# A change to a kernel

A Trainium2 kernel in Tile. Each change is traced through the code before it is run; then its result is given, and at the end why.

## The inputs

From the reference program:

~~~python
D_MODEL = 1024
BATCH = 1
SEQ = 512
DEPTH = 2
CTX_LEN = 256
GRID_W = 64
N_EVEN = (DEPTH + 1) // 2
N_ODD = DEPTH // 2
EPS = 1e-6
MLA_HEADS = 8
QK_NOPE = 64
QK_ROPE = 32
QK_HEAD = QK_NOPE + QK_ROPE
V_HEAD = 64
Q_LORA = 384
KV_LORA = 256
ROPE_BASE = 10000.0
Q_BLOCK = 128
FNET_GROUPS = 4
FNET_GROUP_W = 128
FNET_W = FNET_GROUPS * FNET_GROUP_W
CONF_GROUPS = 4
CONF_W = 512
CONF_WIDTH = 31
SC_W = 512
SC_WIDTH = 3
D_FF = -(-8 * D_MODEL // (3 * 256)) * 256
EVEN_KV_END = Q_LORA + KV_LORA + QK_ROPE
EVEN_IN = EVEN_KV_END + FNET_W
EVEN_MIX = MLA_HEADS * V_HEAD + FNET_W
ODD_IN = 2 * CONF_W + 3 * SC_W
ODD_MIX = CONF_W + SC_W
kernel_name = 'hybrid_mla_fnet_conformer_shortconv_dit'
_drawn_inputs = setup_inputs
def setup_inputs(seed: int = 0) -> dict:
    key = jax.random.key(seed)
    keys = iter(jax.random.split(key, 40))
    def normal(shape, scale):
        return jax.random.normal(next(keys), shape, jnp.float32) * scale
    def gain(shape):
        return 1.0 + 0.05 * jax.random.normal(next(keys), shape, jnp.float32)
    E, O, L, D = N_EVEN, N_ODD, DEPTH, D_MODEL
    return {
        'x': normal((BATCH, SEQ, D), 1.0),
        'c': normal((BATCH, D), 1.0),
        'ctx': normal((BATCH, CTX_LEN, D), 1.0),
        'c_ctx': normal((D,), 1.0),
        'ada_w': normal((L, D, 6 * D), 0.5 * D ** -0.5),
        'ada_b': normal((L, 6 * D), 0.02),
        'norm1_g': gain((L, D)),
        'norm2_g': gain((L, D)),
        'ffn_w1': normal((L, D, D_FF), D ** -0.5),
        'ffn_w3': normal((L, D, D_FF), D ** -0.5),
        'ffn_w2': normal((L, D_FF, D), D_FF ** -0.5),
        'a_w_in': normal((E, D, EVEN_IN), D ** -0.5),
        'a_q_ln_g': gain((E, Q_LORA)),
        'a_kv_ln_g': gain((E, KV_LORA)),
        'a_w_uq': normal((E, Q_LORA, MLA_HEADS, QK_HEAD), Q_LORA ** -0.5),
        'a_w_uk': normal((E, KV_LORA, MLA_HEADS, QK_NOPE), KV_LORA ** -0.5),
        'a_w_uv': normal((E, KV_LORA, MLA_HEADS, V_HEAD), KV_LORA ** -0.5),
        'a_q_norm_g': gain((E, QK_HEAD)),
        'a_k_norm_g': gain((E, QK_HEAD)),
        'a_w_out': normal((E, EVEN_MIX, D), EVEN_MIX ** -0.5),
        'b_w_in': normal((O, D, ODD_IN), D ** -0.5),
        'b_conf_dw': normal((O, CONF_WIDTH, CONF_W), CONF_WIDTH ** -0.5),
        'b_conf_dw_b': normal((O, CONF_W), 0.02),
        'b_conf_ln_g': gain((O, CONF_W)),
        'b_conf_ln_b': normal((O, CONF_W), 0.02),
        'b_sc_dw': normal((O, SC_WIDTH, SC_W), SC_WIDTH ** -0.5),
        'b_w_out': normal((O, ODD_MIX, D), ODD_MIX ** -0.5),
    }
def setup_inputs(seed=0):
    import zlib
    import numpy as np
    out = dict(_drawn_inputs(seed))
    spreads = {}
    factors = {'ctx': 7.054,
     'c_ctx': 2.785,
     'a_q_ln_g': 8.0,
     'a_kv_ln_g': 8.0,
     'a_w_uq': 3.09,
     'a_w_uk': 3.393,
     'a_q_norm_g': 8.0,
     'a_k_norm_g': 8.0,
     'b_conf_dw_b': 8.0,
     'b_conf_ln_g': 49.45,
     'b_conf_ln_b': 122.67,
     'norm2_g': 5.574}
    for name, (base, spread) in spreads.items():
        noise = np.random.default_rng([zlib.crc32(name.encode()), seed]).standard_normal(out[name].shape)
        drawn = base * np.exp(spread * noise) if base else spread * noise
        out[name] = jnp.asarray(drawn.astype(out[name].dtype))
    for name, factor in factors.items():
        out[name] = (out[name] * factor).astype(out[name].dtype)
    return out
~~~

## The kernel

This version passes the check below. Parts that the changes do not touch are left out, as marked.

~~~python
from contextlib import ExitStack
import numpy as np
import concourse.bass as bass
import concourse.tile as tile
from concourse import mybir
from concourse._compat import with_exitstack
F32 = mybir.dt.float32
F32R = mybir.dt.float32r
BF16 = mybir.dt.bfloat16
AF = mybir.ActivationFunctionType
ALU = mybir.AluOpType
AX = mybir.AxisListType
PSUM = bass.MemoryType.PSUM
P = 128
D = 1024
KT = 8
S = 512
HS = 256
CT = 256
NK = CT + S
NH = 8
DH = 96
FF = 22
EPS = 1e-6
NPIN = 1
WU = (2, 0, 8, 9)
DR, CQK = 7, (4, 6, 7)
# ... lines 28 to 33 stand in the diff
ODD_ORDER = "s0 s1 m0 s2 m1 v0 row tk tc tq"
END_ORDER = "p1 p2 O n0 O n1 n2 O O O"
OA = 4
MIX_ORDER = "G0 G3 G2 C0 G1 C2 C3 C1"
SA0, SA1, SC, PU, RB, TB, AB = 1, 20, 15, 6, 3, 5, 2
W2CHUNKS = ((0, 8), (8, 8), (16, 6))
# ... lines 40 to 46 stand in the diff
    ("ada_b", 96), ("norm1", 16), ("norm2", 16), ("qln", 3), ("kvln", 2), ("qg", 1), ("kg", 1),
    ("dw", 124), ("dwb", 4), ("lng", 4), ("lnb", 4), ("scdw", 12),
):
    _VEC[_n] = (_off, _w)
    _off += _w
NVEC = _off
@with_exitstack
def tile_dit(
    ctx: ExitStack, tc: tile.TileContext,
    xT, ctxT, cc, ada, vecs, rows, rope, ident_in, dft128, dft,
    w_in0, w_cq, w_uq, w_uk, w_uv, w_out0, w_in1, w_out1, w1, w3, w13, w2, out,
):
    nc = tc.nc
    V, A, G, T = nc.vector, nc.scalar, nc.gpsimd, nc.tensor
    const = ctx.enter_context(tc.tile_pool(name="const", bufs=1))
    units = ctx.enter_context(tc.tile_pool(name="units", bufs=3))
    big = ctx.enter_context(tc.tile_pool(name="big", bufs=1))
    tmp = ctx.enter_context(tc.tile_pool(name="tmp", bufs=4))
    sm = ctx.enter_context(tc.tile_pool(name="sm", bufs=4))
    pp = ctx.enter_context(tc.tile_pool(name="pp", bufs=8, space=PSUM))
    uid = [0]
    def nm(base):
        uid[0] += 1
        return f"{base}_{uid[0]}"
    def ps(shape=(P, S)):
        return pp.tile([P, S], F32, tag="ps", name=nm("ps"))
    def t2k(n=S):
        return tmp.tile([P, n], F32, tag="t", bufs=TB, name=nm("t"))
    def slot(i, shape, dt=F32):
        return big.tile(shape, dt, tag=f"S{i}", name=nm(f"s{i}"))
    def f32(ap):
        return ap.bitcast(F32)
    def split(hi, lo, src, eng=None):
        A.copy(hi, src)
        (eng or V).tensor_sub(lo, src, f32(hi))
    def hilo():
        return (units.tile([P, D], F32R, tag="whi", bufs=UB, name=nm("whi")),
                units.tile([P, D], F32R, tag="wlo", bufs=UB, name=nm("wlo")))
    def unit(src, n, lo_eng=None, parts=P):
        raw = units.tile([P, D], F32, tag="wraw", bufs=RB, name=nm("wraw"))
        hi, lo = hilo()
        nc.sync.dma_start(raw[:, :n], src)
        split(hi[:, :n], lo[:, :n], raw[:, :n], lo_eng)
        return hi, lo
    def raw_unit(src, n):
        raw = units.tile([P, D], F32, tag="wraw", bufs=RB, name=nm("wraw"))
        nc.sync.dma_start(raw[:, :n], src)
        return raw
# ... lines 95 to 106 left out
    scb = const.tile([P, D], F32, name="scb")
    crow = units.tile([P, D], F32, tag="ada", bufs=AB, name="crow")
    nc.sync.dma_start(crow[0:1, :], cc[0:1, :])
    A.activation(crow[0:1, :], crow[0:1, :], AF.Silu)
    X = [const.tile([P, S], F32, name=f"x{k}") for k in range(KT)]
    for k in range(KT):
# ... lines 113 to 120 left out
    def rsqrt_small(dst, src, n):
        G.tensor_tensor(dst, src, nhalf.to_broadcast([P, n]), ALU.pow)
    def ada_tile(dst, idx, src, scv, raw=None, pin=False):
        if raw is None:
            raw = units.tile([P, D], F32, tag="ada", bufs=AB, name=nm("ada"))
            nc.sync.dma_start(raw, src)
        i = V.tensor_tensor_reduce(raw, raw, scv, 1.0, vc("ada_b", idx), ALU.mult, ALU.add, accum_out=dst)
# ... lines 128 to 130 left out
        if c % 2 and (c < 16 or 24 <= c < 40):
            g = vc("norm1", l * 8 + c // 2) if c < 16 else vc("norm2", l * 8 + (c - 24) // 2)
            A.activation(dst, dst, AF.Identity, scale=g, bias=g)
    mods = {}
    def ada_jobs(l, key, base, n, pin=True):
        m = const.tile([P, n], F32, name=f"m_{l}_{key}")
        mods[l, key] = m
        return [lambda j=j: ada_tile(m[:, j:j + 1], l * 48 + base + j, ada[l * 48 + base + j], scb, pin=pin)
# ... lines 139 to 144 left out
    def pump(n):
        for _ in range(min(n, len(bg))):
            bg.pop(0)()
    def rstd_1(stat_mms, n, count):
        nt = n // P
        st = ps()
        for t in range(nt):
            stat_mms(st[:, 2 * t:2 * t + 2], t)
        ms = sm.tile([P, 4], F32, tag="ms", name=nm("ms"))
        V.tensor_scalar(ms[:, :nt], st[:, 0:2 * nt:2], 1.0 / count, EPS, ALU.mult, ALU.add)
        r = sm.tile([P, 4], F32, tag="r", name=nm("r"))
# ... lines 156 to 164 left out
    def rb_copy(b, n):
        rb = tmp.tile([P, HS], F32, tag="rb", bufs=2, name=nm("rb"))
        A.copy(rb[:, :n], b[:, :n])
        return rb
    def norm_tile(xk, rb, gp, sh, hi, lo, full=None):
        n = xk.shape[-1]
        t = t2k()
        V.scalar_tensor_tensor(t[:, :n], xk, gp, rb, ALU.mult, ALU.mult)
        if full is not None:
            A.activation(full, t[:, :n], AF.Identity, bias=sh)
            split(hi, lo, full)
            return
        A.activation(hi, t[:, :n], AF.Identity, bias=sh)
        V.scalar_tensor_tensor(lo, t[:, :n], sh, f32(hi), ALU.add, ALU.subtract)
# ... lines 179 to 183 left out
    HALF = ((0, HS), (HS, S))
    class Norm:
        def __init__(self, sq, m, full=None):
            self.sq, self.m, self.dg, self.h, self.full, self.fslots = sq, m, {}, None, None, full
        def s1(self, i):
            a, b = HALF[i]
            self.dg[i] = rstd_1(acc_stats(accs[self.sq][:, a:b]), HS, D)
        def s2(self, i):
            if self.h is None:
                self.h = alloc_h()
                if self.fslots is not None:
                    self.full = [slot(i, [P, 4, S]) for i in self.fslots]
            self.rb = rb_copy(rstd_2(self.dg[i], HS), HS)
            self.tiles(i, 0, NK2)
        def s3(self, i):
            self.tiles(i, NK2, KT)
        def tiles(self, i, k0, k1):
            hh, hl = self.h
            a, b = HALF[i]
            for k in range(k0, k1):
                full = None if self.full is None else self.full[k // 4][:, k % 4, a:b]
                norm_tile(X[k][:, a:b], self.rb, scale_col(self.m)(k), shift_col(self.m)(k), hh(k, a, b), hl(k, a, b), full)
    delayed = []
    def later(n, fn):
        delayed.append([n, fn])
# ... lines 209 to 217 left out
    def residual(m, psum, gcol, a, b, sq):
        V.scalar_tensor_tensor(X[m][:, a:b], psum, gcol, X[m][:, a:b], ALU.mult, ALU.add)
        if sq is None:
            return
        if m == 0:
            accs[sq] = tmp.tile([P, S], F32, tag="acc", bufs=1, name=nm("acc"))
# ... lines 224 to 232 left out
    def warm(n, src):
        for _ in range(n):
            T.matmul(wps[:, :P], ones, src[:, :P], start=True, stop=True)
    acc0 = tmp.tile([P, S], F32, tag="acc", bufs=1, name="acc0")
    for k in range(KT):
        q = acc0 if k == 0 else t2k()
        tc.keep_in_program_order(A.activation(q, X[k], AF.Square))
        if k > 0:
            warm(WU[0] if k < KT - 1 else WU[1], X[k])
            V.tensor_add(acc0, acc0, q)
    for i in range(2):
        tc.keep_in_program_order(A.copy(scb[:, i * S:(i + 1) * S], cps[i]))
# ... lines 245 to 247 left out
    wkr = slot("6a", [P, KT, 2, 32], F32R)
    sccb = slot("6b", [P, D])
# ... lines 250 to 254 left out
    for k in range(KT):
        apair = slot((11, 12, 13)[k % 3], [P, 2, D])
        for s in range(2):
            nc.sync.dma_start(apair[:, s, :], ada[2 * k + s])
        raw = units.tile([P, D], F32, tag="wraw", bufs=RB, name=nm("wraw"))
        nc.sync.dma_start(raw[:, :800], w_in0[k])
        parts = ((wkv[k // 4][:, k % 4], raw[:, :256]), (wkr[:, k], raw[:, 256:288]), (wfn[k // 2][:, k % 2], raw[:, 288:800]))
        def hi_parts():
            for d, r in parts:
                A.copy(d[:, 0, :], r)
        def lo_parts():
            for d, r in parts:
                (G if d is parts[1][0] else V).tensor_sub(d[:, 1, :], r, f32(d[:, 0, :]))
# ... lines 268 to 271 left out
        if k == 0:
            r0 = rstd_1(acc_stats(acc0), S, D)
# ... lines 274 to 278 left out
            fn_ps = [ps() for _ in range(4)]
# ... lines 280 to 283 left out
        if k in CQK:
            cqw[len(cqw)] = unit(w_cq[len(cqw)], D)
        if k == 0:
            lo_parts()
            rb0 = tmp.tile([P, S], F32, tag="acc", bufs=1, name="rb0")
            A.copy(rb0, b)
        st, sp = k == 0, k == KT - 1
        for i in range(2):
            mm3(kv_ps[i], wkvt(k, 0, i), wkvt(k, 1, i), h_hi(k), h_lo(k), st, sp)
        mm3(kr_ps[:32], wkvt(k, 0, 2), wkvt(k, 1, 2), h_hi(k), h_lo(k), st, sp)
        for i in range(4):
            c = slice(i * P, (i + 1) * P)
            mm3(fn_ps[i], wfn[k // 2][:, k % 2, 0, c], wfn[k // 2][:, k % 2, 1, c], h_hi(k), h_lo(k), st, sp)
    kr = const.tile([P, 6, 32], F32, name="kr")
    def kr_tok(p, t0, nt):
        kT = t2k()
        A.copy(kT[:32, :nt * P], p[:32, :nt * P])
        o = ps()
        def piece(t):
            T.transpose(o[:, t * 32:(t + 1) * 32], kT[:32, t * P:(t + 1) * P], ident[:32, :32])
            if t == nt - 1:
                V.tensor_copy(kr[:, t0:t0 + nt, :].rearrange("p t c -> p (t c)"), o[:, :nt * 32])
        return [lambda t=t: piece(t) for t in range(nt)]
    drips = []
    def drip(n=1):
        for _ in range(min(n, len(drips))):
            drips.pop(0)()
# ... lines 311 to 313 left out
    r_kv = sm.tile([P, 6], F32, tag="r_kv", bufs=1, name="r_kv")
    r_q = sm.tile([P, 4], F32, tag="r_q", bufs=1, name="r_q")
    def evac_lat(psums, n, hi, lo, gname, r_dst, count):
        sqt = []
        for i, p in enumerate(psums):
# ... lines 319 to 322 left out
            else:
                sqt.append(q)
            g = vc(gname, i)
            A.activation(hi[i], p[:, :n], AF.Identity, scale=g)
            if lo is None:
                continue
            V.scalar_tensor_tensor(lo[i], p[:, :n], g, f32(hi[i]), ALU.mult, ALU.subtract)
        nt = n // P
        st = ps()
        def piece(t, i):
            T.matmul(st[:, 2 * t:2 * t + 2], sqt[i][:, t * P:(t + 1) * P], ones[:, 0:2],
                     start=(i == 0), stop=(i == len(sqt) - 1))
            if t == nt - 1 and i == len(sqt) - 1:
                ms = sm.tile([P, 4], F32, tag="ms", name=nm("ms"))
                V.tensor_scalar(ms[:, :nt], st[:, 0:2 * nt:2], 1.0 / count, EPS, ALU.mult, ALU.add)
# ... lines 338 to 342 left out
    for i in range(4):
        A.copy(xf[:, i, :], fn_ps[i])
# ... lines 345 to 370 left out
    A.activation(sccb, sccb, AF.Silu)
    cx = slot(13, [P, KT, CT])
# ... lines 373 to 375 left out
    def ctx_ada(k, s):
        def f():
            if k == 2:
                ada_tile(cm[:, 2 * k + s:2 * k + s + 1], 2 * k + s, ada[2 * k + s], sccb, pin=True)
                return
            if s == 0:
                cst["a"] = slot((11, 12, None, 14, 2, 3, 2, 3)[k], [P, 2, D])
                nc.sync.dma_start(cst["a"], ada[2 * k:2 * k + 2].rearrange("s p d -> p s d"))
            ada_tile(cm[:, 2 * k + s:2 * k + s + 1], 2 * k + s, None, sccb, cst["a"][:, s, :], pin=True)
        return f
    def ctx_sq(k):
        def f():
            if k == 0:
                cst["acc"] = tmp.tile([P, S], F32, tag="acc", bufs=1, name="cacc")
# ... lines 390 to 395 left out
    def ctx_s1():
        cst["dg"] = rstd_1(acc_stats(cst["acc"][:, :CT]), CT, D)
    def ctx_s2():
        cst["rb"] = rb_copy(rstd_2(cst["dg"], CT), CT)
    def ctx_h(k):
        def f():
            if k == 0:
                cst["h"] = [slot(i, [P, KT, CT], F32R) for i in (2, 3)]
# ... lines 404 to 407 left out
    def cq_unit(i):
        def f():
            wh, wl = cqw.get(i) or unit(w_cq[i], D)
            p = ps()
            for k in range(KT):
                c = slice(k * P, (k + 1) * P)
                mm3(p, wh[:, c], wl[:, c], h_hi(k), h_lo(k), k == 0, k == KT - 1)
                if i > 0 or k > DR:
                    drip()
            cq_ps.append(p)
        return f
    ada_c = [ctx_ada(k, s) for k in range(KT) for s in range(2)]
    csq = [ctx_sq(k) for k in range(KT)]
    cjobs = csq[:4] + ada_c[:4] + csq[4:] + ada_c[4:8] + [ctx_s1] + ada_c[8:12] + [ctx_s2] + ada_c[12:]
    cjobs += [ctx_h(k) for k in range(KT)]
# ... lines 423 to 428 left out
    def out_proj(w_src, nk, hi, lo, gcol, sq, nxt=None):
        ust = {}
        pm = 8 // nk
        def step(m, a, b, k0=0, k1=nk):
            def f():
                if m // pm not in ust:
                    ust[m // pm] = unit(w_src[m // pm], D)
# ... lines 436 to 439 left out
                for k in range(k0, k1):
                    c = slice(((m % pm) * nk + k) * P, ((m % pm) * nk + k + 1) * P)
                    mm3(p, wh[:, c], wl[:, c], hi(k, a, b), lo(k, a, b), k == 0, k == nk - 1)
# ... lines 443 to 445 left out
        if nxt is None:
# ... lines 447 to 449 left out
        steps = early + [step(m, 0, S, nk - 1 if m < len(early) else 0) for m in range(h)] + [step(m, 0, HS) for m in range(h, 8)]
        tail = [step(m, HS, S) for m in range(h, 8)]
        tail.insert(a2, lambda: nxt.s2(0))
        tail.insert(a1, lambda: nxt.s1(0))
        return steps + tail + [lambda: nxt.s3(0)]
# ... lines 455 to 457 left out
    def f_load():
        fst["cs"] = slot(8, [P, 4, 512])
        nc.sync.dma_start(fst["cs"], dft)
        fst["d"] = tmp.tile([P, HS], F32, tag="rb", bufs=2, name="dft128")
        nc.sync.dma_start(fst["d"], dft128)
        fst["fa"] = slot(0, [P, 2, 4, 256])
    def f_a(g, tt):
        def f():
            for t in (tt, tt + 1):
                p = ps()
                T.matmul(p[:, :256], xf[:, g, t * P:(t + 1) * P], fst["d"], start=True, stop=True)
                A.copy(fst["fa"][:, g % 2, t, :], p[:, :256])
                drip()
        return f
    def f_b(g, s):
        def f():
# ... lines 474 to 482 left out
            A.copy(q[:, :255], p[:, c])
            y = t2k()
            A.copy(y[:, 0:257:256], pc[:, 0:257:256])
            V.tensor_sub(y[:, 1:256], pc[:, 1:256], q[:, :255])
            V.tensor_add(y[:, 257:512][:, ::-1], pc[:, 1:256], q[:, :255])
            split(yf_h[:, g, :], yf_l[:, g, :], y)
        return f
    fsteps = [f_load]
    for g in range(5):
        for s in range(2):
            if g < 4:
                fsteps.append(f_a(g, 2 * s))
            if g > 0:
                fsteps.append(f_b(g - 1, s))
# ... lines 497 to 499 left out
    def kr_prep(t0, nt):
        def f():
            ksq = t2k()
            n = nt * 32
            src = kr[:, t0:t0 + nt, :]
            V.tensor_mul(ksq[:, :n].rearrange("p (t c) -> p t c", c=32), src, src)
            V.reduce_sum(krs[:, t0:t0 + nt], ksq[:, :n].rearrange("p (t c) -> p t c", c=32), axis=AX.X)
            V.tensor_scalar(krs[:, t0:t0 + nt], krs[:, t0:t0 + nt], DH * EPS, None, ALU.add)
            if t0 == 0:
# ... lines 509 to 522 left out
    def k_load():
        kst["uk"] = unit(w_uk, D)
    def v_load():
        kst["uv"] = unit(w_uv, D)
# ... lines 527 to 530 left out
    def kv_a(t):
        def f():
# ... lines 533 to 540 left out
            A.activation(q, kp, AF.Square, scale=rc)
            ss = sm.tile([P, NH], F32, tag="ss", name=nm("ss"))
            V.reduce_sum(ss, q.rearrange("p (h c) -> p h c", c=64), axis=AX.X)
            V.tensor_scalar(ss, ss, krs[:, t:t + 1], 1.0 / DH, ALU.add, ALU.mult)
            rh = sm.tile([P, NH], F32, tag="rh", name=nm("rh"))
# ... lines 546 to 548 left out
    def kv_v(t):
        def f():
# ... lines 551 to 557 left out
            A.activation(vh[t], vp.rearrange("p (h c) -> p h c", c=64), AF.Identity, scale=rc)
        return f
    def kv_b(t):
        def f():
            kp, rh = kst[t]
            rs = sm.tile([P, NH], F32, tag="rs", name=nm("rs"))
            V.tensor_scalar(rs, rh, r_kv[:, t:t + 1], None, ALU.mult)
            if ktok[t // 2] is None:
# ... lines 566 to 573 left out
    def q_load():
        u = slot(1, [P, 2, 768])
        nc.sync.dma_start(u, w_uq[0:2].rearrange("i p c -> p i c"))
        kst["uq"] = [u[:, 0, :], u[:, 1, :], raw_unit(w_uq[2], 768)]
    def q_a(t):
        def f():
            uq = kst["uq"]
            tc_ = slice(t * P, (t + 1) * P)
            ss = sm.tile([P, NH], F32, tag="ss", name=nm("ss"))
            qps = []
            for hf in range(2):
# ... lines 585 to 588 left out
                qps.append(p)
                q = t2k()
                A.activation(q[:, :384], p[:, :384], AF.Square, scale=r_q[:, t:t + 1])
                V.reduce_sum(ss[:, hf * 4:hf * 4 + 4], q[:, :384].rearrange("p (h c) -> p h c", c=DH), axis=AX.X)
            V.tensor_scalar(ss, ss, 1.0 / DH, EPS, ALU.mult, ALU.add)
            rh = sm.tile([P, NH], F32, tag="rh", name=nm("rh"))
# ... lines 595 to 597 left out
    def q_b(t):
        def f():
            qps, rh = kst["q", t]
            rs = sm.tile([P, NH], F32, tag="rs", name=nm("rs"))
            V.tensor_scalar(rs, rh, r_q[:, t:t + 1], None, ALU.mult)
            if qtok[t // 2] is None:
# ... lines 604 to 619 left out
    def ctx_proj():
# ... lines 621 to 623 left out
        for i in range(2):
            for k in range(KT):
                mm3(kvc_ps[i][:, :CT], wkvt(k, 0, i), wkvt(k, 1, i),
                    hc_h[:, k, :], hc_l[:, k, :], k == 0, k == KT - 1)
        for k in range(KT):
            mm3(krc_ps[:32, :CT], wkvt(k, 0, 2), wkvt(k, 1, 2), hc_h[:, k, :], hc_l[:, k, :], k == 0, k == KT - 1)
# ... lines 630 to 641 left out
    A.copy(identr, ident)
    def a_alloc():
        for i in (2, 13):
            kt = slot(i, [P, 2048], F32R)
            kTt.append(kt[:, :2 * NK].rearrange("p (s c) -> p s c", s=2))
            if i == 2:
                ost["nmx"] = kt[:, 2 * NK:2 * NK + 388].rearrange("p (t c) -> p t c", t=4)
                G.memset(f32(ost["nmx"]), 0.0)
            G.memset(f32(kTt[-1][96:97, 0, :]), 1.0)
        ost["qT"] = slot(14, [P, 2, 2, S], F32R)
        p5 = slot(5, [P, 2, D])
        ost["pb"] = [None, p5[:, 0], None, p5[:, 1], None, slot("6b", [P, D])]
    ost = {}
    def tr_evac(dst, o, n, p, g):
        A.activation(dst[0:96, 0, o:o + n], p[:96, :n], AF.Identity, scale=g)
        V.scalar_tensor_tensor(dst[0:96, 1, o:o + n], p[:96, :n], g, f32(dst[0:96, 0, o:o + n]),
                               ALU.mult, ALU.subtract)
# ... lines 659 to 675 left out
    def a_max(h, tp):
        def f():
            kT, qT = kTt[h % 2], ost["qT"][:, h % 2]
            if tp == 0:
                ost["mx", h] = sm.tile([P, 8], F32, tag="mx", name=nm("mx"))
# ... lines 681 to 690 left out
            if tp == 1:
                V.tensor_max(mx[:, 0:4], mx[:, 0:4], mx[:, 4:8])
                V.tensor_scalar(ost["nmx"][:, :, 96], mx[:, 0:4], -1.0, None, ALU.mult)
        return f
    def a_row(h):
        def f():
# ... lines 697 to 700 left out
            A.copy(qT[96:97, 0, :], p[96:97, :])
        return f
    def a_score(h, tp):
        def f():
            kT, qT = kTt[h % 2], ost["qT"][:, h % 2]
            raw = ost["pb"][(3 * h + tp) % 6]
            if raw is None:
                raw = units.tile([P, D], F32, tag="wraw", bufs=RB, name=nm("praw"))
            for s in range(2):
# ... lines 710 to 715 left out
                A.activation(raw[:, s * S:(s + 1) * S], p, AF.Exp, scale=float(DH) ** -0.5)
            ost["p", h, tp] = raw
        return f
    def a_av(j, tp):
        def f():
# ... lines 721 to 733 left out
            if tp == 2:
                ost["sr", j] = t2k()
                A.copy(ost["sr", j], su)
                ost["or"] = t2k()
                A.copy(ost["or"], p)
        return f
    def a_nrm(j, i):
        def f():
            if i == 0:
                st = ps()
                for t in range(4):
                    T.matmul(st[:, 2 * t:2 * t + 2], ost["sr", j][:, t * P:(t + 1) * P], sel, start=True, stop=True)
                r = sm.tile([P, 8], F32, tag="rs", name=nm("rs"))
                V.reciprocal(r, st[:, 0:8])
                ost["r"] = r
            elif i == 1:
# ... lines 750 to 754 left out
            else:
                if j % 2 == 0:
                    o_t.append(slot((9, 10)[j // 2], [P, 2, 2, S], F32R))
                d = o_t[j // 2][:, j % 2]
                V.tensor_mul(ost["or"], ost["or"], ost["rb"])
                split(d[:, 0, :], d[:, 1, :], ost["or"])
# ... lines 761 to 767 left out
    for h in range(NH):
        made = {f"s{i}": a_score(h, i) for i in range(3)}
        if h + 1 < NH:
            made.update(m0=a_max(h + 1, 0), m1=a_max(h + 1, 1), row=a_row(h + 1))
        if h + 2 < NH:
            made.update(tq=a_trq(h + 2), tk=a_trk(h + 2, 2, 4), tc=a_trk(h + 2, 0, 2))
        j = h // 2
        made.update({f"v{i}": a_av(j, i) for i in range(3)})
        if j > 0:
            made.update({f"p{i}": a_av(j - 1, i) for i in range(3)})
            made.update({f"n{i}": a_nrm(j - 1, i) for i in range(3)})
        asteps += [made[x] for x in (EVEN_ORDER, ODD_ORDER)[h % 2].split() if x in made]
    g1s = ada_jobs(0, "g1", 16, 8)
    s2s = ada_jobs(0, "s2", 24, 16)
    weave(pre, (g1s + s2s)[:SA0])
    weave(asteps, (g1s + s2s)[SA0:SA1])
    n2_0 = Norm("n2_0", mods[0, "s2"])
    def mix(i):
        def f(k, a, b):
# ... lines 787 to 793 stand in the diff
            raw = raw_unit(src, D)
            u = slot(i, [P, 2, D], F32R)
            split(u[:, 0, :], u[:, 1, :], raw)
            head.append((u[:, 0, :], u[:, 1, :]))
        return head
    oout = out_proj(w_out0, 8, mix(0), mix(1), mods[0, "g1"], "n2_0", n2_0)
    end = {f"p{i}": a_av(NH // 2 - 1, i) for i in range(3)}
    end.update({f"n{i}": a_nrm(NH // 2 - 1, i) for i in range(3)})
    last, pos = [], 0
    for x in END_ORDER.split():
        if x == "O":
            last.append(oout[pos])
            pos += 1
        else:
            last.append(end[x])
    weave(last, (g1s + s2s)[SA1:])
    head0 = head_units(0)
    for f in oout[pos:]:
        f()
    def proj(srcs, nrm, done, first=3, lo_eng=None, head=(), mid=None):
        hh, hl = nrm.h
        n = len(srcs)
        head = list(head)
        head += [unit(s, D, lo_eng) for s in srcs[len(head):first]]
        pss = [ps() for _ in range(first)]
        def mm(u, k, a, b):
            c = slice(k * P, (k + 1) * P)
            wh, wl = head[u]
            mm3(pss[u][:, a:b], wh[:, c], wl[:, c], hh(k, a, b), hl(k, a, b), k == 0, k == KT - 1)
        for k in range(KT):
            for u in range(first):
                mm(u, k, 0, HS)
            if k == PH[0]:
                nrm.s1(1)
# ... lines 828 to 841 stand in the diff
                mm3(p, wh[:, c], wl[:, c], hh(k), hl(k), k == 0, k == KT - 1)
            done(i, p)
    def ffn(l, nrm, head, sq_next=None, make_next=None):
        gt = {}
        held = {}
        def done(i, p):
            f = i // 2
            if i % 2 == 0:
                s = t2k()
                A.activation(s, p, AF.Silu)
                held[f] = s
                return
            g = t2k()
            V.tensor_mul(g, p, held.pop(f))
            if f in (4, 5):
                gt[f] = slot(("6a", "6b")[f % 2], [P, 2, S], F32R)
            elif f % 2 == 0:
                d = slot(4 + f // 2, [P, 2, 2, S], F32R)
                gt[f], gt[f + 1] = d[:, 0], d[:, 1]
            split(gt[f][:, 0, :], gt[f][:, 1, :], g)
            pump(2)
        proj(ffn_srcs(l), nrm, done, NF, head=head)
        g2 = mods[l, "g2"]
        for mt in range(KT):
            chunks = [unit(w2[l, mt, :, a:a + n, :], n * P) for a, n in W2CHUNKS]
            p = ps()
            nxt = None
            if mt == KT - 1 and make_next is not None:
                pump(len(bg))
                nxt = make_next()
            for hf, (a, b) in enumerate(((0, S),) if mt < KT - 1 else HALF):
                for ci, ((wh, wl), (k0, n)) in enumerate(zip(chunks, W2CHUNKS)):
                    for kk in range(n):
                        f = k0 + kk
                        c = slice(kk * P, (kk + 1) * P)
                        mm3(p[:, a:b], wh[:, c], wl[:, c], gt[f][:, 0, a:b], gt[f][:, 1, a:b], f == 0, f == FF - 1)
                        if nxt is not None and hf == 1 and f in FH:
                            (nxt.s1, nxt.s2)[FH.index(f)](0)
                residual(mt, p[:, a:b], g2[:, mt:mt + 1], a, b, sq_next)
                if sq_next is None:
                    nc.sync.dma_start(out[mt, :, a:b], X[mt][:, a:b])
            pump(2)
# ... lines 884 to 900 stand in the diff
            f = i // 2
            if i % 2 == 0:
                s = t2k()
                A.activation(s, p, AF.Silu)
                held[f] = s
                return
            g = t2k()
# ... lines 908 to 913 stand in the diff
            V.tensor_sub(lo4[:, :, a], lo4[:, :, a], lo4[:, :, b])
# ... lines 915 to 1025 stand in the diff
    bg.extend(ada_jobs(1, "s2", 24, 16))
    bg.extend(ada_jobs(1, "g2", 40, 8))
    n1_1 = ffn(0, n2_0, head0, "n1_1",
               lambda: Norm("n1_1", mods[1, "s1"]))
    cbuf = slot(12, [P, 2, 1028])
    sc_h = slot(13, [P, 4, S], F32R)
    sc_l = slot(14, [P, 4, S], F32R)
    cf = {}
    st1 = {}
    cq_ = []
    gq_ = []
    def cpump(n):
        for i in range(n):
            if not cq_:
                return
            q = cq_[i % min(2, len(cq_))]
            q.pop(0)()
            if not q:
                cq_.remove(q)
    def gpump(n):
        for _ in range(min(n, len(gq_))):
            gq_.pop(0)[1]()
    def conv_jobs(j, cp):
# ... lines 1049 to 1054 left out
        def first():
            A.activation(acc, cp[:, 0:S], AF.Identity, scale=vec[:, o:o + 1], bias=vc("dwb", j))
        def tap(dst, src, w):
            V.scalar_tensor_tensor(dst, cp[:, w:w + S], vec[:, o + w:o + w + 1], src, ALU.mult, ALU.add)
        def gtap(w):
            d = part if w == nd else cbuf[:, w % 2, 516:516 + S]
            A.activation(d, cp[:, w:w + S], AF.Identity, scale=vec[:, o + w:o + w + 1])
            if w > nd:
                G.tensor_add(part, part, d)
# ... lines 1064 to 1070 left out
        jobs = [first]
        for w in range(1, nd):
            jobs.append(lambda w=w: tap(st1["acc", j] if w == 30 else acc, acc, w))
        if ng:
            jobs.append(merge)
        jobs.append(lambda: later(2, lambda: ln(j)))
        return jobs
    def ln(j):
# ... lines 1079 to 1081 left out
        V.scalar_tensor_tensor(acc, p, -1.0 / P, acc, ALU.mult, ALU.add)
        q = t2k()
        A.activation(q, acc, AF.Square)
        def s1():
            dg = rstd_1(acc_stats(q), S, P)
            later(1, lambda: s2(dg))
        def s2(dg):
            V.tensor_mul(acc, acc, rstd_2(dg, S))
            y = t2k()
            A.activation(y, acc, AF.Silu, scale=vc("lng", j), bias=vc("lnb", j))
            cf[j] = slot((4, 5, "6a", 7)[j], [P, 2, S], F32R)
            split(cf[j][:, 0, :], cf[j][:, 1, :], y)
        later(1, s1)
    order = [(x, int(g[1])) for g in MIX_ORDER.split() for x in ("ga" if g[0] == "G" else "cxb")]
    uidx = {"a": 0, "g": 4, "b": 8, "c": 12, "x": 16}
    def done1(i, p):
# ... lines 1098 to 1102 left out
        elif kind == "a":
            cp = slot((4, 5, "6a", 7)[j], [P, 542])
            G.memset(cp[:, 0:15], 0.0)
            G.memset(cp[:, 527:542], 0.0)
            V.tensor_mul(cp[:, 15:527], p, st1["g"])
            cq_.append(conv_jobs(j, cp))
        elif kind == "c":
            s = t2k()
            A.copy(s, p)
            st1["c"] = s
        elif kind == "x":
            u = cbuf[:, 0, 0:514]
            G.memset(u[:, 0:1], 0.0)
            G.memset(u[:, 513:514], 0.0)
            V.tensor_mul(u[:, 1:513], p, st1["c"])
            o = _VEC["scdw"][0] + 3 * j
            y = t2k()
            A.activation(y, u[:, 0:512], AF.Identity, scale=vec[:, o:o + 1])
            V.scalar_tensor_tensor(y, u[:, 1:513], vec[:, o + 1:o + 2], y, ALU.mult, ALU.add)
            V.scalar_tensor_tensor(y, u[:, 2:514], vec[:, o + 2:o + 3], y, ALU.mult, ALU.add)
            st1["y"] = y
        else:
            y = t2k()
            V.tensor_mul(y, p, st1["y"])
            split(sc_h[:, j, :], sc_l[:, j, :], y)
        cpump(PU)
        gpump(GU)
        tick()
    proj([w_in1[uidx[k] + j] for k, j in order], n1_1, done1, lo_eng=G)
    g1b = mods[1, "g1"]
    for f in out_proj(w_out1[1], 4, lambda k, a, b: sc_h[:, k, a:b], lambda k, a, b: sc_l[:, k, a:b], g1b, None):
        f()
        cpump(PU)
        gpump(GU)
# ... lines 1137 to 1147 stand in the diff
    ang = np.concatenate([(t // 64).astype(np.float32)[:, None] * inv, (t % 64).astype(np.float32)[:, None] * inv], -1)
    rope = np.concatenate([np.cos(ang), np.sin(ang)], -1).astype(np.float32)
    rope = rope.reshape(4, P, 32).transpose(1, 0, 2)
    i = np.arange(P)
    a = 2 * np.pi * np.outer(i, i) / P
    d128 = (np.concatenate([np.cos(a), np.sin(a)], 1) / np.sqrt(P)).astype(np.float32)
    a = 2 * np.pi * (np.outer(np.arange(S), np.arange(257)) % S) / S
    dft = (np.concatenate([np.cos(a), np.sin(a[:, 1:256])], 1) / np.sqrt(S)).astype(np.float32)
    return rope, d128, dft.reshape(4, P, 512).transpose(1, 0, 2), np.eye(P, dtype=np.float32)
def _unit_cols(w, m):
    k, n = w.shape
    return w.reshape(k // P, P, n // m, m).transpose(2, 1, 0, 3).reshape(n // m, P, (k // P) * m)
def kernel(**inputs):
    import concourse.bacc as _bacc
    from concourse.bass_utils import run_bass_kernel_spmd as _run
    v = {k: np.asarray(a) for k, a in inputs.items()}
    def cols(a):
        return a.reshape(-1, P).T
# ... lines 1166 to 1170 left out
    ada = v["ada_w"].reshape(2, D, 48, P).transpose(0, 2, 3, 1)[:, ordr].reshape(96, P, D)
# ... lines 1172 to 1183 left out
    def out_units(w):
        return w.reshape(2, 4, P, 4, 2, P).transpose(0, 3, 2, 4, 1, 5).reshape(2, 4, P, D)
    w1, w3 = (np.stack([_unit_cols(v[k][l], P) for l in range(2)]) for k in ("ffn_w1", "ffn_w3"))
    arrays = {
# ... lines 1188 to 1190 left out
        "ada": ada,
# ... lines 1192 to 1202 left out
        "w1": w1, "w3": w3,
        "w13": np.concatenate([w3[1:, NPL:, :, 512:], w1[1:, NPL:], w3[1:, NPL:, :, :512]], 3),
        "w2": np.stack([_unit_cols(v["ffn_w2"][l], P).reshape(8, P, FF, P) for l in range(2)]),
# ... lines 1206 to 1208 left out
    for name, a in arrays.items():
        a = np.ascontiguousarray(a)
        feed[f"in_{name}"] = a
        args.append(nc.dram_tensor(f"in_{name}", a.shape, mybir.dt.from_np(a.dtype), kind="ExternalInput").ap())
    args.append(nc.dram_tensor("out_0", (8, P, S), F32, kind="ExternalOutput").ap())
# ... lines 1214 to 1217 left out
    return np.ascontiguousarray(got.reshape(D, S).T)[None]
~~~

## The check

Each version is built for the chip and then run in the instruction-level simulator with its race detector on. The run must end, and the outputs must be finite and agree with the reference within bounds. A version can fail by a data race, a semaphore race, a deadlock, NaN or inf, wrong values, a read of memory that it has not written, or a refusal by the build. The simulator fills memory that was never written with NaN and refuses most reads of bytes that still belong to an earlier tile. Tile gives a tile its slot at its first write; tiles of one tag take their slots in the order in which the code first writes them, while other ready work may be reordered; a deadlock over slots is found when the kernel is built. The race detector takes semaphore waits and drains, with what follows from them, as order. Queue order serves between TensorE's matmuls and transposes, except in the row-tile case below; on another engine it does not order a compute instruction's write after an earlier compute instruction's read, whatever the distance. It also counts as data races, when nothing orders them, two engines on one PSUM bank and 32-partition quadrant, reads included; two matmuls from different row tiles of one tiling mode into one bank and quadrant; and two Pool instructions in which different Q7 cores both read or both write the same 16 partitions, the cores being counted from each operand's start partition. A wait on an engine's compute instruction covers its earlier compute instructions. Most reads of SBUF or PSUM bytes last written under another tensor's name are refused, padding included.

## Change 1, to the kernel above

~~~diff
--- before.py
+++ after.py
@@ -28,6 +28,7 @@
 GT, GU = (3, 4, 7, 5), 4
 OH = {8: (5, 1, 2), 4: (2, 1, 2)}
 FH = (5, 14)
+TS = 3
 PH = (2, 3)
 HU, NF, NK2 = (14, 13, 8), 5, 5
 EVEN_ORDER = "m0 p1 p2 s0 m1 s1 s2 n0 tk row n1 n2 tq tc"
@@ -40,7 +41,7 @@
 SEGS = ((0, 8), (8, 7), (15, 7))
 NPL = 3
 UB = 5
-SL = (1,)
+BLK = {1: tuple(range(NPL, FF))}
 _VEC = {}
 _off = 0
 for _n, _w in (
@@ -787,7 +788,7 @@
             return (yf_h, yf_l)[i][:, k, a:b] if k < 4 else o_t[(k - 4) // 2][:, k % 2, i, a:b]
         return f
     def ffn_srcs(l):
-        return [w[l, f] for f in range(NPL if l in SL else FF) for w in (w1, w3)]
+        return [w[l, f] for f in range(NPL if l in BLK else FF) for w in (w1, w3)]
     def head_units(l):
         head = []
         for i, src in zip(HU, ffn_srcs(l)):
@@ -828,14 +829,14 @@
             if k == PH[1]:
                 nrm.s2(1)
                 nrm.s3(1)
-        if mid is not None:
-            mid()
         for u in range(first):
             for k in range(KT):
                 mm(u, k, HS, S)
             done(u, pss[u])
         for i in range(first, n):
             wh, wl = unit(srcs[i], D, lo_eng)
+            if i == n - 1 and mid is not None:
+                mid()
             p = ps()
             for k in range(KT):
                 c = slice(k * P, (k + 1) * P)
@@ -884,17 +885,25 @@
         if nxt is not None:
             nxt.s3(0)
         return nxt
-    TSL = (11, 12, 5, 7)
-    GSL = (4, 6, 13, 14)
-    def ffn_strassen(l, nrm, head):
+    TSL = ((9, 10, 11, 12), (11, 12, 5, 7))
+    GSL = ((4, 6, 5, 7), (4, 6, 13, 14))
+    RSL = ((13, 14), (8, 9))
+    def ffn_blocks(l, nrm, head, sq_next=None, make_next=None):
         gt, held, st = {}, {}, {}
         left, right = (0, HS), (HS, S)
+        blk = BLK[l]
+        def wblk(f):
+            return w13[l - 1, f - NPL]
+        def sum_tile(i):
+            if i % 3 == 0:
+                return slot(10, [P, D])
+            return units.tile([P, D], F32, tag="ada", bufs=AB, name=nm("s13"))
         def gslot(f):
             i = next(f - a for a, n in SEGS if a <= f < a + n)
-            if GSL[i // 2] == 6:
+            if GSL[l][i // 2] == 6:
                 gt[f] = slot(("6a", "6b")[i % 2], [P, 2, S], F32R)
             elif i % 2 == 0:
-                d = slot(GSL[i // 2], [P, 2, 2, S], F32R)
+                d = slot(GSL[l][i // 2], [P, 2, 2, S], F32R)
                 gt[f], gt[f + 1] = d[:, 0], d[:, 1]
             return gt[f]
         def done(i, p):
@@ -908,6 +917,7 @@
             V.tensor_mul(g, p, held.pop(f))
             d = gslot(f)
             split(d[:, 0, :], d[:, 1, :], g)
+            pump(2)
         def forms():
             lo4, hi4 = nrm.full
             a, b = slice(0, HS), slice(HS, S)
@@ -915,111 +925,195 @@
             V.tensor_sub(lo4[:, :, b], hi4[:, :, b], lo4[:, :, b])
             V.tensor_add(hi4[:, :, b], hi4[:, :, b], lo4[:, :, a])
             V.tensor_sub(hi4[:, :, a], hi4[:, :, b], hi4[:, :, a])
-            th = [slot(i, [P, 4, S], F32R) for i in TSL[:2]]
-            tl = [slot(i, [P, 4, S], F32R) for i in TSL[2:]]
-            for x, c in ((0, a), (0, b), (1, b), (1, a)):
+            th = [slot(i, [P, 4, S], F32R) for i in TSL[l][:2]]
+            tl = [slot(i, [P, 4, S], F32R) for i in TSL[l][2:]]
+            for x, c in ((1, b), (0, a), (0, b), (1, a)):
                 split(th[x][:, :, c], tl[x][:, :, c], nrm.full[x][:, :, c])
             def t_op(x, half):
                 return lambda kk: (th[x][:, kk, half[0]:half[1]], tl[x][:, kk, half[0]:half[1]])
             st["T1"], st["T3"], st["T4"], st["T2"] = t_op(0, left), t_op(0, right), t_op(1, left), t_op(1, right)
-        raws = {}
-        def load(f):
-            if f >= FF:
-                return
-            w = w13[l - SL[0], f - NPL]
-            raw = slot(RSL[f % 3], [P, 3, S])
-            nc.sync.dma_start(raw, w[:, :3 * S].rearrange("p (q c) -> p q c", q=3))
-            s13 = units.tile([P, D], F32, tag="ada", bufs=AB, name=nm("s13"))
-            for q in range(2):
-                nc.sync.dma_start(s13[:, q * S:(q + 1) * S], w[:, 3 * S:])
-            G.dma_start(s13, w[:, :D], accum_op=ALU.add)
-            raws[f] = raw, s13, w
-        RSL = (8, 9, 10)
-        wf = {}
+        raws, sums, wf = {}, {}, {}
         def view(u, o):
             return lambda kk: tuple(x[:, o + kk * P:o + (kk + 1) * P] for x in u)
-        def prep1(f):
-            raw, s13, w = raws[f]
+        def load_raw(i):
+            if i < len(blk):
+                raws[blk[i]] = raw = slot(RSL[l][i % 2], [P, 3, S])
+                nc.sync.dma_start(raw, wblk(blk[i])[:, :3 * S].rearrange("p (q c) -> p q c", q=3))
+        def load_sums(i):
+            if i < len(blk):
+                w = wblk(blk[i])
+                sums[blk[i]] = s13 = sum_tile(i)
+                for q in range(2):
+                    nc.sync.dma_start(s13[:, q * S:(q + 1) * S], w[:, 3 * S:])
+                G.dma_start(s13, w[:, :D], accum_op=ALU.add)
+        def prep_block(f):
+            w = wf[f] = {}
+            raw, s13 = raws[f], sums[f]
             a22, a11, a12 = (raw[:, q, :] for q in range(3))
-            ua, u13 = hilo(), hilo()
-            split(*ua, raw[:, 1:3, :].rearrange("p q c -> p (q c)"))
-            split(*u13, s13)
-            s24 = units.tile([P, D], F32, tag="wraw", bufs=RB, name=nm("s24"))
-            V.tensor_add(s24[:, :S], s13[:, :S], a11)
-            V.tensor_add(s24[:, S:], a12, s24[:, :S])
-            wf[f] = {"a11": view(ua, 0), "a12": view(ua, S), "s1": view(u13, 0), "s3": view(u13, S), "s24": s24}
-        def prep2(f):
-            raw, _, _ = raws.pop(f)
-            u24 = hilo()
-            u22 = units.tile([P, 2, S], F32R, tag="wraw", bufs=RB, name=nm("u22"))
-            split(*u24, wf[f].pop("s24"))
-            split(u22[:, 0, :], u22[:, 1, :], raw[:, 0, :])
-            wf[f].update({"s2": view(u24, 0), "s4": view(u24, S), "a22": view((u22[:, 0, :], u22[:, 1, :]), 0)})
+            def pair(u, x, y):
+                w[x], w[y] = view(u, 0), view(u, S)
+            def a():
+                w["ua"] = ua = hilo()
+                A.copy(ua[0], raw[:, 1:3, :].rearrange("p q c -> p (q c)"))
+            def b():
+                w["s24"] = units.tile([P, D], F32, tag="wraw", bufs=RB, name=nm("s24"))
+                V.tensor_add(w["s24"][:, :S], s13[:, :S], a11)
+            def c():
+                V.tensor_add(w["s24"][:, S:], a12, w["s24"][:, :S])
+            def d():
+                ua = w.pop("ua")
+                V.tensor_sub(ua[1], raw[:, 1:3, :].rearrange("p q c -> p (q c)"), f32(ua[0]))
+                pair(ua, "a11", "a12")
+            def e():
+                u = hilo()
+                split(*u, w.pop("s24"))
+                pair(u, "s2", "s4")
+            def g():
+                u = hilo()
+                split(*u, s13)
+                pair(u, "s1", "s3")
+            def h():
+                u = units.tile([P, 2, S], F32R, tag="wraw", bufs=RB, name=nm("u22"))
+                split(u[:, 0, :], u[:, 1, :], a22)
+                w["a22"] = view((u[:, 0, :], u[:, 1, :]), 0)
+            return [a, b, c, d, e, g, h]
+        def two_units(dst, srcs, n):
+            keep = []
+            def load():
+                for x in srcs:
+                    r = raw_unit(x, n)
+                    keep.append((r, *hilo()))
+            def hi(i):
+                r, h_, l_ = keep[i]
+                A.copy(h_[:, :n], r[:, :n])
+            def lo(i):
+                r, h_, l_ = keep[i]
+                V.tensor_sub(l_[:, :n], r[:, :n], f32(h_[:, :n]))
+                dst.append((h_, l_))
+            def none():
+                pass
+            return load, [lambda: hi(0), lambda: lo(0), none, lambda: hi(1), lambda: lo(1), none, none]
         def prod(o, wv, bv, start=True):
             for kk in range(4):
                 wh, wl = wv(kk)
                 bh, bl = bv(kk)
                 for i, (w, b) in enumerate(((wh, bh), (wh, bl), (wl, bh))):
                     T.matmul(o, w, b, start=start and kk == 0 and i == 0, stop=kk == 3 and i == 2, skip_group_check=True)
-        def job(f, nf):
+        def nothing():
+            pass
+        def block_window(f, tail, prep, after):
             w = wf.pop(f)
             hh, hl = nrm.h
             def h_op(x, half):
                 return lambda kk: (hh(4 * x + kk, *half), hl(4 * x + kk, *half))
-            load(f + 2)
             b1, b2, b3 = ps(), ps(), ps()
-            m6, c11, m7, m4, m5 = b1[:, :HS], b1[:, HS:], b2[:, :HS], b2[:, HS:], b3[:, :HS]
+            c11, m6, m7, m5 = b1[:, :HS], b2[:, :HS], b2[:, HS:], b3[:, :HS]
             q, c = t2k(), t2k()
+            tail[0]()
+            prep[1]()
+            tail[1]()
+            prod(c11, w["a11"], h_op(0, left))
+            A.copy(q[:, HS:], c11)
+            prep[2]()
+            tail[2]()
+            prod(m6, w["s2"], st["T2"])
+            V.tensor_sub(q[:, :HS], q[:, HS:], m6)
+            prep[3]()
+            prep[4]()
             prod(m5, w["s1"], st["T1"])
             prod(m7, w["s3"], st["T3"])
-            prod(m6, w["s2"], st["T2"])
-            prod(c11, w["a11"], h_op(0, left))
-            A.copy(q[:, HS:], c11)
-            if nf < FF:
-                prep1(nf)
-            V.tensor_sub(q[:, :HS], q[:, HS:], m6)
             V.tensor_add(c[:, HS:], q[:, :HS], m7)
             V.tensor_add(c[:, :HS], c[:, HS:], m5)
-            prod(m4, w["a22"], st["T4"])
+            prep[5]()
+            prod(m6, w["a22"], st["T4"])
+            V.tensor_add(c[:, HS:], c[:, HS:], m6)
+            prep[6]()
             prod(c11, w["a12"], h_op(1, left), False)
+            A.activation(q[:, HS:], c11, AF.Silu)
+            after()
             prod(m5, w["s4"], h_op(1, right), False)
-            if nf < FF:
-                prep2(nf)
-            V.tensor_add(c[:, HS:], c[:, HS:], m4)
-            A.activation(q[:, HS:], c11, AF.Silu)
-            V.tensor_add(q[:, :HS], q[:, :HS], m5)
-            A.activation(q[:, :HS], q[:, :HS], AF.Silu)
-            V.tensor_mul(c, c, q)
-            d = gslot(f)
-            for o, i in ((0, HS), (HS, 0)):
-                A.activation(d[:, 0, o:o + HS], c[:, i:i + HS], AF.Identity, scale=-1.0)
-                V.scalar_tensor_tensor(d[:, 1, o:o + HS], c[:, i:i + HS], -1.0, f32(d[:, 0, o:o + HS]), ALU.mult, ALU.subtract)
+            def t0():
+                V.tensor_add(q[:, :HS], q[:, :HS], m5)
+                A.activation(q[:, :HS], q[:, :HS], AF.Silu)
+            def t1():
+                V.tensor_mul(c, c, q)
+            def t2():
+                d = gslot(f)
+                for o, i in ((HS, 0), (0, HS)):
+                    A.activation(d[:, 0, o:o + HS], c[:, i:i + HS], AF.Identity, scale=-1.0)
+                    V.scalar_tensor_tensor(d[:, 1, o:o + HS], c[:, i:i + HS], -1.0, f32(d[:, 0, o:o + HS]), ALU.mult, ALU.subtract)
+            return [t0, t1, t2]
+        def run_prep(p, k0=0):
+            for x in p[k0:]:
+                x()
         def mid():
             forms()
-            load(NPL)
-            load(NPL + 1)
-            prep1(NPL)
-            prep2(NPL)
+            for i in range(3):
+                load_sums(i)
+            for i in range(2):
+                load_raw(i)
+            run_prep(prep_block(blk[0]))
         proj(ffn_srcs(l), nrm, done, NF, head=head, mid=mid)
         g2 = mods[l, "g2"]
+        ctx2 = tc.manual_schedule()
+        ctx2.__enter__()
+        tail = [nothing] * 3
+        ready = {blk[0]: True}
         for a, n in SEGS:
-            for f in range(max(a, NPL), a + n):
-                job(f, f + 1)
-            wu = {}
+            last = a + n == FF
+            first = max(a, NPL)
+            wu = []
+            def w2src(mt):
+                return w2[l, mt, :, a:a + n, :]
+            nxt_prep = None
+            for f in range(first, a + n):
+                i = blk.index(f)
+                load_sums(i + 3)
+                load_raw(i + 2)
+                if f == a + n - 1:
+                    prep = wprep
+                else:
+                    prep = nxt_prep or prep_block(f + 1)
+                    if nxt_prep is None:
+                        prep[0]()
+                nxt_prep = None
+                after = nothing
+                if f + 2 < a + n:
+                    nxt_prep = prep_block(f + 2)
+                    after = nxt_prep[0]
+                elif f + 2 == a + n:
+                    wload, wprep = two_units(wu, [w2src(0), w2src(1)], n * P)
+                    wload()
+                    after = wprep[0]
+                tail = block_window(f, tail, prep, after)
+            raw2 = [raw_unit(w2src(2), n * P)]
             def down(mt, c0, c1, p):
-                if mt not in wu:
-                    wu[mt] = unit(w2[l, mt, :, a:a + n, :], n * P)
                 wh, wl = wu[mt]
                 for kk in range(n):
                     c = slice(kk * P, (kk + 1) * P)
                     mm3(p[:, c0:c1], wh[:, c], wl[:, c], gt[a + kk][:, 0, c0:c1], gt[a + kk][:, 1, c0:c1], kk == 0, kk == n - 1)
                 residual(mt, p[:, c0:c1], g2[:, mt:mt + 1], c0, c1, None)
-                if a + n == FF:
+                if last:
                     nc.sync.dma_start(out[mt, :, c0:c1], X[mt][:, c0:c1])
+            for x in tail:
+                x()
+            tail = [nothing] * 3
             for mt in range(KT):
+                if mt + 3 < KT:
+                    raw2.append(raw_unit(w2src(mt + 3), n * P))
+                if mt + 2 < KT:
+                    u = hilo()
+                    split(u[0][:, :n * P], u[1][:, :n * P], raw2.pop(0)[:, :n * P])
+                    wu.append(u)
+                if not last and mt == KT - 3:
+                    pn = prep_block(a + n)
+                    run_prep(pn[:4])
+                if not last and mt == KT - 2:
+                    run_prep(pn[4:])
                 p = ps()
-                for c0, c1 in HALF if a + n == FF and mt == KT - 1 else ((0, S),):
+                for c0, c1 in HALF if last and mt == KT - 1 else ((0, S),):
                     down(mt, c0, c1, p)
+        ctx2.__exit__(None, None, None)
     bg.extend(ada_jobs(0, "g2", 40, 8))
     bg.extend(ada_jobs(1, "s1", 0, 16))
     bg.extend(ada_jobs(1, "g1", 16, 8))
@@ -1137,11 +1231,11 @@
         tick()
     cpump(200)
     flush()
-    n2_1 = Norm("n2_1", mods[1, "s2"], (9, 10))
+    n2_1 = Norm("n2_1", mods[1, "s2"], (13, 14))
     head1 = head_units(1)
     for f in out_proj(w_out1[0], 4, lambda k, a, b: cf[k][:, 0, a:b], lambda k, a, b: cf[k][:, 1, a:b], g1b, "n2_1", n2_1):
         f()
-    ffn_strassen(1, n2_1, head1)
+    ffn_blocks(1, n2_1, head1)
 def _consts():
     t = np.arange(S)
     inv = (np.float32(10000.0) ** (-np.arange(8, dtype=np.float32) / np.float32(8))).astype(np.float32)
~~~

### Trace

**Step 1. The hunks in order.**
- `TS = 3` is a new constant that no printed line reads. `SL` becomes `BLK`, with blocks 3 to 21 for layer 1.
- `ffn_srcs` tests `l in BLK`. Layer 1 still gives 6 sources.
- `proj` calls `mid` at the last unit instead of before the second-half loop.
- `TSL`, `GSL` and `RSL` become indexed by layer. For layer 1 they are (11, 12, 5, 7), (4, 6, 13, 14) and (8, 9). Sum tiles go in `S10` or in tag `ada`.
- `done` gains `pump(2)`. `forms` changes its split order.
- Loads, preparation and windows are rewritten over tags `whi`, `wlo`, `wraw`, `ada`, `t`, and over three PSUM banks per window.
- The segment loop runs inside `tc.manual_schedule()`, with w2 units loaded ahead.
- `n2_1`'s full slots move from (9, 10) to (13, 14).

**Step 2. Block indices.** `blk.index(f)` maps f=3 to 0, a middle f=10 to 7, and f=21 to 18. `load_sums(18+3)` and `load_raw(18+2)` fall outside 19 blocks, and `if i < len(blk)` skips both. In `SEGS` (0,8) the windows are f=3 to 7. At f=6, `f + 2 == a + n` makes `wprep`, and f=7 uses it. Block 8 is prepared at mt=5 and mt=6 from raws and sums loaded at f=6 and f=5. Every key exists before its read.

**Step 3. Raw and sum slots.** At f=3, `load_raw(2)` takes `RSL[1][0]` = 8, which block 3 used. `run_prep(prep_block(blk[0]))` has already read that raw tile. `load_sums(3)` takes `S10`, whose block-3 sum was read in the same preparation. The two `ada` tiles carry i%3 of 1 and 2, matching `AB` = 2. `G.dma_start(..., accum_op=ALU.add)` is issued from Pool, the engine the Trainium skill ("DMA: Bandwidth & Descriptors") requires for accumulation. Its two plain loads write the same tile, so a tracked dependency stands before it.

**Step 4. Is `hilo` short at `UB` = 5 in program order?** Entering window f, the live pairs are ua(f), u24(f), u13(f) and ua(f+1). `prep[4]` adds u24(f+1), making 5. `prep[5]` needs a sixth, but `prod(m5, w["s1"], ...)` and `prod(m7, w["s3"], ...)` precede it and are u13(f)'s last readers, so u13(f) can return. `after()` takes ua(f+2) once the `a12` product has ended ua(f). This fits with a free-pool allocator. For `wraw`, u22(f+1) is made at `prep[6]`, after the `a22` product, so at most s24(f+1), the u22s and a w2 raw compete for three slots. The builder's manual-order details are not printed, and no finding is drawn from them.

**Step 5. PSUM.** `c11` is alone in b1. Its later `a12` product with `start` False adds, because no other start touches b1. `m5` is alone in b3, so adding s4 onto it is sound. `m6` and `m7` share b2, and the second `m6` start clears the bank's bits but not m7's data. That agrees with the page "PSUM — Partial Sum Buffer", and m7 is not accumulated again. Vector reads beside matmul writes in b2 are same-bank pairs that Tile serializes. The sums of terms match the removed window: c = q − m6 + m7, its left part plus m5, its right part plus the `a22` product.

**Step 6. `mid` moved.** With `first` = 5 and n = 6, `i == n - 1` holds at i=5, so `mid` still runs once. It allocates raw tiles in `S8` and `S9`, after the emission of head unit 2's reads (`S8`). `forms` reads `nrm.full`, which `s2` and `s3` wrote for both halves at `PH`. No fault is seen here.

**Step 7. Full slots 13 and 14.** Who else holds those tags at this time? `sc_h` and `sc_l` do, but their readers are in `out_proj(w_out1[1], ...)`, earlier in the code. That pair closes.

The next owner is the head. `HU` is (14, 13, 8), and `head1 = head_units(1)` runs `u = slot(i, [P, 2, D], F32R)` and `split(u[:, 0, :], ...)`. So head unit 0 sits in `S14`, head unit 1 in `S13` and head unit 2 in `S8`. Pool `big` has `bufs=1`, giving each tag one slot.

**Step 8. Order of first writes.** `head1` is built before the loop over `out_proj(w_out1[0], ...)`. Inside that loop `nxt.s2(0)` runs `self.full = [slot(i, [P, 4, S]) for i in self.fslots]`, now with 13 and 14. Its `tiles(0, 0, 5)` calls `norm_tile`. For k=0 to 3, `A.activation(full, t[:, :n], AF.Identity, bias=sh)` writes the new `S13` tile, and for k=4 it writes the `S14` tile. Tiles of one tag are first written in code order, so head unit 1 holds `S13` first and the full tile needs its release.

**Step 9. When is head unit 1 released?** Its matmul readers are all in `proj`: `mm(u, k, 0, HS)` with u=1, k=0 to 7, and `mm(u, k, HS, S)` with u=1. No matmul reads the head before `proj`. The release depends on every accessor.

Can those matmuls run without the full tile? `mm3(pss[u][:, a:b], wh[:, c], wl[:, c], hh(k, a, b), hl(k, a, b), ...)` needs the normalized halves. With `full` set, `norm_tile` fills them only by `split(hi, lo, full)`, which reads the full tile just written. The matmul at k=0 therefore waits on that split, the split on the write to full in `S13`, the write on head unit 1's release, and the release on the matmul. The cycle is closed.

**Step 10. Does some line break the cycle?** The earlier tuple (9, 10) shared no tag with `HU`. After the change `HU` is unchanged, `n2_1` is still built with slots, and `s2` still allocates before `proj`. Reordering cannot help, since each edge is a data or slot dependency. `S14` closes a second cycle through head unit 0 and k=4 to 7. Layer 0 is untouched: `n2_0` has no full slots.

**Step 11. Weighing.** The slot cycle in `S13` and `S14` is certain on every schedule and is found when the kernel is built, before any simulated value. Whether `manual_schedule` accepts this code is not shown, and no other printed place fails. The forecast is a deadlock over slots at build.

Verdict before the run: it deadlocks (chance of passing: 3 in 100).

### Result

The version deadlocked.

~~~text
DeadlockException: Deadlock detected!
Tile s8_1194_7237 (needed by I-7238, InstDMACopy from kernel.py::941) is waiting for a slot of tag 'S8' of pool 'big' (bufs=1); all of that tag's slots are held by s8_1100_6563.
Tile s10_1207_7291 (needed by I-7292, InstDMACopy from kernel.py::947) is waiting for a slot of tag 'S10' of pool 'big' (bufs=1); all of that tag's slots are held by s10_1191_7225.
Tile s13_1138_6768 (needed by I-6777, InstActivation from kernel.py::175) is waiting for a slot of tag 'S13' of pool 'big' (bufs=1); all of that tag's slots are held by s13_1098_6558.
Tile s14_1139_6769 (needed by I-6797, InstActivation from kernel.py::175) is waiting for a slot of tag 'S14' of pool 'big' (bufs=1); all of that tag's slots are held by s14_1096_6553.
Tile t_1147_6813 (needed by I-6814, InstActivation from kernel.py::228) is waiting for a slot of tag 't' of pool 'tmp' (bufs=5); all of that tag's slots are held by t_1142_6775, t_1143_6780, t_1144_6785, t_1145_6790, t_1146_6795.
If the tiles on a line above must be live at the same time, raise bufs= for their tag or give some of them another tag.
  line 1308, in kernel: with tile.TileContext(nc) as tc:
~~~

## Trying a fix

Steps 8 to 10 found this fault: full tiles s13_1138 and s14_1139 wait for head tiles s13_1098 and s14_1096, whose releases need matmuls downstream of the full tiles. The S8, S10 and t lines are downstream waits. The same slip threatens wraw: u22(f), two w2 raws and s24(f+1) exceed its three slots.

~~~diff
--- before.py
+++ after.py
@@ -980,8 +980,6 @@
         def two_units(dst, srcs, n):
             keep = []
-            def load():
-                for x in srcs:
-                    r = raw_unit(x, n)
-                    keep.append((r, *hilo()))
+            def load(i):
+                keep.append((raw_unit(srcs[i], n), *hilo()))
             def hi(i):
                 r, h_, l_ = keep[i]
@@ -1084,7 +1082,9 @@
                 elif f + 2 == a + n:
                     wload, wprep = two_units(wu, [w2src(0), w2src(1)], n * P)
-                    wload()
+                    wload(0)
                     after = wprep[0]
                 tail = block_window(f, tail, prep, after)
+                if f + 2 == a + n:
+                    wload(1)
             raw2 = [raw_unit(w2src(2), n * P)]
             def down(mt, c0, c1, p):
@@ -1232,5 +1232,5 @@
     cpump(200)
     flush()
-    n2_1 = Norm("n2_1", mods[1, "s2"], (13, 14))
+    n2_1 = Norm("n2_1", mods[1, "s2"], (9, 10))
     head1 = head_units(1)
     for f in out_proj(w_out1[0], 4, lambda k, a, b: cf[k][:, 0, a:b], lambda k, a, b: cf[k][:, 1, a:b], g1b, "n2_1", n2_1):
~~~

Full tiles in S9 and S10 share no tag with the heads, and forms() reads them before blocks claim those tags. Loading the second w2 raw after the window holds wraw at u22, one raw and s24, then u22 and both raws, never four. hilo peaks at its five. The whole block path was hidden by the first deadlock, so manual ordering or a race there may still fail; the counts favour a pass. Chance of passing: 70 in 100.

The patched version passed the check.

The run confirms that with `n2_1` on (9, 10) the build ends and the check passes; the patched version was not run on a chip. It is a cure, without added waits for the old cycle. It gives up the move of the full tiles to 13 and 14, and the second w2 raw's load ahead of window a+n-2. The `wload` hunks were not tested alone, so neither their need nor the `wraw` lock is proven.

## Why change 1 failed

The rule that decides the case comes from the code: with `bufs=1` a tag has one slot, the head is written first, and it cannot be released before matmuls that need the later tile's values. Before the change, (9, 10) shared no tag with `HU` = (14, 13, 8), and that protected these lines. The build stops while ordering instructions, so no program exists.

The trace in hindsight. Steps 7 to 9 decided it.

Step 4 is false in "a w2 raw": `wload()` writes two. At f=6 they join u22(6), and `prep[1]` then writes s24(7), making four live tiles for `RB` = 3. On Vector, s24(7) precedes `V.tensor_sub(q[:, :HS], q[:, HS:], m6)`, which the `a22` product needs before it can free u22(6). In manual order this likely locks too (not run). The patched version puts `wload(1)` after the window and lacks the excess.

Step 11's "no other printed place fails" is therefore unsupported: it missed this place. Step 6 is false in "for both halves at `PH`": only `nrm.s1(1)`, `nrm.s2(1)` and `nrm.s3(1)` run there, while `out_proj` runs `nxt.s2(0)` and `nxt.s3(0)` for the first half before `proj`. Both still come before `forms()`, so the forecast does not change. That `manual_schedule` accepts the block path, which step 11 left open, is shown by the patched version's pass. How it treats a missing slot, the detail that step 4 left undecided, stays open.

To carry over. When a tile in a `bufs=1` pool moves to another tag, list every holder of that tag up to its last reader, and check whether that reader needs the moved tile, directly or through what is computed from it. Where loads are moved ahead, count each tile live in their tag at the next first write.
